# A change to a kernel

A Trainium2 kernel in Tile. Each change is traced through the code before it is run; then its result is given, and at the end why.

## The inputs

From the reference program:

~~~python
D_MODEL = 2048
BATCH = 1
SEQ = 512
DEPTH = 1
CHUNK = 64
N_LEFT_CHUNKS = 8
BAND = (N_LEFT_CHUNKS + 1) * CHUNK
CONV_CH = D_MODEL
CONV_WIDTH = 31
N_HEADS = 16
HEAD_DIM = 128
ATTN_W = N_HEADS * HEAD_DIM
MAX_REL = 128
N_REL = (CHUNK - 1) + MAX_REL + 1
PEER_HEADS = 8
PEER_KEYS = 128
N_EXPERTS = PEER_KEYS * PEER_KEYS
PEER_QDIM = 256
PEER_HALF = PEER_QDIM // 2
PEER_TOPK = 16
TOKEN_BLOCK = 128
EPS = 1e-6
IN_COLS = 2 * CONV_CH + 3 * ATTN_W + 2 * D_MODEL
kernel_name = "hybrid_conv_chunkattn_peer_block"
_drawn_inputs = setup_inputs
def setup_inputs(seed: int = 0) -> dict:
    key = jax.random.key(seed)
    ks = jax.random.split(key, 20)
    L, D, C, A = DEPTH, D_MODEL, CONV_CH, ATTN_W
    nrm = lambda k, shape, s: jax.random.normal(k, shape, jnp.float32) * s
    return {
        "x": nrm(ks[0], (BATCH, SEQ, D), 1.0),
        "norm1_g": 1.0 + nrm(ks[1], (L, D), 0.02),
        "w_in": nrm(ks[2], (L, D, IN_COLS), D ** -0.5),
        "conv_dw_w": nrm(ks[3], (L, CONV_WIDTH, C), CONV_WIDTH ** -0.5),
        "conv_dw_b": nrm(ks[4], (L, C), 0.02),
        "conv_ln_g": 1.0 + nrm(ks[5], (L, C), 0.02),
        "conv_ln_b": nrm(ks[6], (L, C), 0.02),
        "w_conv_out": nrm(ks[7], (L, C, D), C ** -0.5),
        "q_norm_g": 1.0 + nrm(ks[8], (L, HEAD_DIM), 0.02),
        "k_norm_g": 1.0 + nrm(ks[9], (L, HEAD_DIM), 0.02),
        "rel_bias": nrm(ks[10], (L, N_HEADS, N_REL), 0.1),
        "w_attn_o": nrm(ks[11], (L, A, D), A ** -0.5),
        "w_out": nrm(ks[12], (L, D, D), D ** -0.5),
        "norm2_g": 1.0 + nrm(ks[13], (L, D), 0.02),
        "w_query": nrm(ks[14], (L, D, PEER_HEADS * PEER_QDIM), D ** -0.5),
        "sub_keys_1": nrm(ks[15], (L, PEER_KEYS, PEER_HALF), PEER_HALF ** -0.5),
        "sub_keys_2": nrm(ks[16], (L, PEER_KEYS, PEER_HALF), PEER_HALF ** -0.5),
        "expert_u": nrm(ks[17], (L, N_EXPERTS, D), D ** -0.5),
        "expert_v": nrm(ks[18], (L, N_EXPERTS, D), PEER_HEADS ** -0.5),
    }
def setup_inputs(seed=0):
    import zlib
    import numpy as np
    out = dict(_drawn_inputs(seed))
    spreads = {}
    factors = {'norm1_g': 3.075,
     'conv_ln_g': 12.421,
     'conv_ln_b': 13.484,
     'q_norm_g': 8.0,
     'k_norm_g': 8.0,
     'rel_bias': 11.011,
     'conv_dw_b': 6.433,
     'norm2_g': 5.171}
    for name, (base, spread) in spreads.items():
        noise = np.random.default_rng([zlib.crc32(name.encode()), seed]).standard_normal(out[name].shape)
        drawn = base * np.exp(spread * noise) if base else spread * noise
        out[name] = __import__('jax').numpy.asarray(drawn.astype(out[name].dtype))
    for name, factor in factors.items():
        out[name] = (out[name] * factor).astype(out[name].dtype)
    return out
~~~

## The kernel

This version passes the check below. Parts that the changes do not touch are left out, as marked.

~~~python
from collections import deque
from contextlib import ExitStack
import numpy as np
import concourse.bass as bass
import concourse.tile as tile
import concourse.bacc as bacc
from concourse import mybir
from concourse.bass_utils import run_bass_kernel_spmd
from concourse.masks import make_identity
F32 = mybir.dt.float32
F32R = mybir.dt.float32r
BF16 = mybir.dt.bfloat16
F16 = mybir.dt.float16
U32 = mybir.dt.uint32
U16 = mybir.dt.uint16
AF = mybir.ActivationFunctionType
ALU = mybir.AluOpType
AX = mybir.AxisListType
PSUM = bass.MemoryType.PSUM
DRAM = bass.MemoryType.DRAM
P = 128
T = 512
D = 2048
KG = 4
NH = 16
TAPS = 31
PAD = TAPS - 1
EPS = 1e-6
NEG = -1e30
LOW = -3e38
SCALE = 128 ** -0.5
PH = 8
TK = 16
ND = 384
NB = ND // 32
GS = 2.0 ** 15
UPB = 8
BUD_B = 6.0
BUD_C = 3.0
BUD_I = 7.0
BUD_K = 2.6
SGB = 2
GRATE = 1.05
V_G1, V_G2, V_DWB, V_LNG, V_LNB = 0, 16, 32, 48, 64
V_DW = 80
V_QG = V_DW + 16 * TAPS
V_KG = V_QG + 1
V_N = V_KG + 1
class Net:
    def __init__(self, nc, tc, A):
        self.nc, self.tc, self.A = nc, tc, A
        self.bg = deque()
        self.gq = deque()
        self.gacc, self.grate = 0.0, GRATE
        self.subs = []
    def push(self, cost, fn):
        self.bg.append((cost, fn))
    def run_bg(self, budget):
        while self.bg and budget > 0:
            c, fn = self.bg.popleft()
            fn()
            budget -= c
    def add(self, src, ncol, mm, pre=None, post=None, budget=8.0):
        self.subs.append((src, ncol, mm, pre, post, budget))
    def run(self):
# ... lines 66 to 68 left out
        def pieces(i):
            return [(k, k + 1) for k in range(4)] if i == 0 else [(0, 4)]
        def load(i):
            src, ncol = self.subs[i][:2]
            raw = self.wp.tile([P, 4, ncol], F32, tag="raw", name="raw", bufs=3)
            for a, b in pieces(i):
                nc.sync.dma_start(raw[:, a:b, :], src[:, a:b, :])
            raws[i] = raw
        def split(i):
            raw = raws.pop(i)
            ncol = self.subs[i][1]
            hi = self.wp.tile([P, 4, ncol], F32R, tag="whi", name="whi", bufs=2)
            lo = self.wp.tile([P, 4, ncol], F32R, tag="wlo", name="wlo", bufs=2)
            for a, b in pieces(i):
                nc.scalar.copy(hi[:, a:b, :], raw[:, a:b, :])
                self.last = nc.vector.tensor_tensor(lo[:, a:b, :], raw[:, a:b, :], hi[:, a:b, :].bitcast(F32), op=ALU.subtract)
            splits[i] = (hi, lo)
        load(0)
        for i in range(n):
# ... lines 88 to 95 left out
            if i + 1 < n:
                split(i + 1)
            mm(*splits.pop(i))
            if post:
                post()
            self.run_bg(budget)
            self.gacc = min(self.gacc + self.grate, 3.0)
            while self.gq and self.gacc >= 1.0:
                self.gq.popleft()()
                self.gacc -= 1.0
        self.run_bg(1e9)
    def after_split(self, ins, wait=False):
        self.tc.add_manual_dep(getattr(ins, "ins", ins), getattr(self.last, "ins", self.last).name,
                               mybir.DependencyInfo(mybir.DependencyClass.Sync if wait
                                                    else mybir.DependencyClass.NoSync, mybir.DependencyReason.DATA),
                               reason="pace")
    def mm3(self, out, w, a, start, stop):
        nc = self.nc
        (wh, wl), (ah, al) = w, a
        nc.tensor.matmul(out, wh, ah, start=start, stop=False)
        nc.tensor.matmul(out, wh, al, start=False, stop=False)
        nc.tensor.matmul(out, wl, ah, start=False, stop=stop)
def build(nc, tc, A):
    N = Net(nc, tc, A)
    es = ExitStack()
    cst = es.enter_context(tc.tile_pool(name="cst", bufs=1))
    wp = N.wp = es.enter_context(tc.tile_pool(name="wp", bufs=2))
    actp = es.enter_context(tc.tile_pool(name="actp", bufs=8))
    psa = es.enter_context(tc.tile_pool(name="psa", bufs=4, space=PSUM))
    psx = es.enter_context(tc.tile_pool(name="psx", bufs=2, space=PSUM))
    drp = es.enter_context(tc.tile_pool(name="drp", bufs=1, space=DRAM))
    def act_tile(name):
        return actp.tile([P, 4, T], F32R, tag="act", name=name, bufs=8)
    vec = cst.tile([P, V_N], F32, name="vec")
    nc.gpsimd.dma_start(vec, A["vec"])
    ident = cst.tile([P, P], F32, name="ident")
    make_identity(nc, ident)
    ones = cst.tile([P, P], F32, name="ones")
    nc.vector.memset(ones, 1.0 / D)
    def vcol(o, k):
        return vec[:, o + k:o + k + 1]
    u2_d = [drp.tile([P, 4, T], F32, name=f"u2d{k}") for k in range(KG)]
    sg_d = [drp.tile([P, 4, T], F32, name=f"sgd{c}") for c in range(8)]
    o_d = [drp.tile([P, 4, T], F32, name=f"od{k}") for k in range(KG)]
    x1_d = [drp.tile([P, 4, T], F32, name=f"x1d{k}") for k in range(KG)]
    x3_d = drp.tile([P, 4, T], F32, name="x3_d")
    ge_d = [drp.tile([P, 4, ND], F32, name=f"ged{g}") for g in range(32)]
    g_d = drp.tile([32, P, NB, 4, 32], F32, name="g_d")
    def rsqrt(new, src, n, scale=1.0):
        v, a, r = new("rv"), new("ra"), new("rr")
        nc.vector.tensor_scalar(v, src, scale, EPS, op0=ALU.mult, op1=ALU.add)
        nc.scalar.activation(a, v, AF.Ln)
        nc.scalar.activation(r, a, AF.Exp, scale=-0.5)
        nc.vector.tensor_tensor(a, r, r, op=ALU.mult)
        nc.vector.scalar_tensor_tensor(a, v, -0.5, a, op0=ALU.mult, op1=ALU.mult)
        nc.vector.scalar_tensor_tensor(r, a, 1.5, r, op0=ALU.add, op1=ALU.mult)
        return r
    def split_into(hi, lo, src):
        nc.scalar.copy(hi, src)
        nc.vector.tensor_tensor(lo, src, hi.bitcast(F32), op=ALU.subtract)
    def split_act(src, name):
        hi, lo = act_tile(name + "h"), act_tile(name + "l")
        split_into(hi, lo, src)
        return hi, lo
    def split_scaled(src4, goff, kg, name):
        hi, lo = act_tile(name + "h"), act_tile(name + "l")
        for k in range(4):
            g = vcol(goff, kg * 4 + k)
            nc.scalar.activation(hi[:, k, :], src4[:, k, :], AF.Copy, scale=g)
            nc.vector.scalar_tensor_tensor(lo[:, k, :], src4[:, k, :], g, hi[:, k, :].bitcast(F32),
                                           op0=ALU.mult, op1=ALU.subtract)
        return hi, lo
    def resplit(src4, goff, kg, rinv, new, name, n=T, extra=None):
        hi, lo = act_tile(name + "h"), act_tile(name + "l")
        for k in range(4):
            t = new("rstmp")
            nc.vector.scalar_tensor_tensor(t, src4[:, k, :], vcol(goff, kg * 4 + k), rinv,
                                           op0=ALU.mult, op1=ALU.mult)
            split_into(hi[:, k, :n], lo[:, k, :n], t[:, :n])
            if extra:
                extra(k, t)
        return hi, lo
    def add_fm(src, act, evac, nchunk, pre=None, post=None, budget=8.0, n=T):
        st = {}
        for c in range(nchunk):
            for kg in range(KG):
                def mm(hi, lo, c=c, kg=kg):
                    if kg == 0:
                        st[c] = [psa.tile([P, T], F32, tag="acc", name="acc", bufs=4) for _ in range(4)]
                    ah, al = act(c, kg)
                    for ct in range(4):
                        acc = st[c][ct]
                        sl = slice(ct * P, ct * P + P)
                        for k in range(4):
                            N.mm3(acc[:, :n], (hi[:, k, sl], lo[:, k, sl]), (ah[:, k, :n], al[:, k, :n]),
                                  kg == 0 and k == 0, kg == 3 and k == 3)
                        if kg == 3:
                            evac(c, ct, acc)
                N.add(src(c, kg).rearrange("p (k n) -> p k n", k=4), T, mm, (lambda c=c, kg=kg: pre(c, kg)) if pre else None,
                      (lambda c=c, kg=kg: post(c, kg)) if post else None, budget)
    S = {}
    esB = ExitStack()
    cvp = esB.enter_context(tc.tile_pool(name="cvp", bufs=1))
    esX = ExitStack()
    xp = esX.enter_context(tc.tile_pool(name="xp", bufs=1, side="right"))
    def xtmp(name):
        return xp.tile([P, T], F32, tag="xt", name=name, bufs=5)
    xs = []
    for kg in range(KG):
        t = xp.tile([P, 4, T], F32, name=f"x{kg}")
# ... lines 206 to 213 left out
    def pre_b(c, kg):
        if c == 0:
            if kg == 0:
                hx.append(split_scaled(xs[0], V_G1, 0, "xg"))
                for k in range(1, KG):
                    nc.scalar.dma_start(xs[k], A["xT"][k].rearrange("p (k t) -> p k t", k=4))
            if kg < 3:
                hx.append(split_scaled(xs[kg + 1], V_G1, kg + 1, "xg"))
    def squares(kg):
        for k in range(4):
            if kg == 0 and k == 0:
                nc.scalar.activation(ssa, xs[0][:, 0, :], AF.Square)
            else:
                sq = xtmp("sqa")
                nc.scalar.activation(sq, xs[kg][:, k, :], AF.Square)
                nc.vector.tensor_tensor(ssa, ssa, sq, op=ALU.add)
    usum = cvp.tile([P, T], F32, name="usum")
    def evac_b(c, ct, acc):
# ... lines 232 to 236 left out
        if not val:
            s = cvp.tile([P, T], F32, tag="sig", name="sig", bufs=4)
# ... lines 239 to 241 left out
        u = cvp.tile([P, T + PAD], F32, tag="upad", name="upad", bufs=UPB)
# ... lines 243 to 246 left out
        def taps(a, b):
            if a == 0:
                r["a"] = cvp.tile([P, T], F32, tag="cacc", name="cacc", bufs=2)
# ... lines 250 to 255 left out
            if b == TAPS:
                if ch == 0:
                    nc.vector.tensor_copy(usum, r["a"])
                else:
                    nc.vector.tensor_tensor(usum, usum, r["a"], op=ALU.add)
                nc.gpsimd.dma_start(u2_d[ch // 4][:, ch % 4, :], r["a"])
        for a in range(0, TAPS, 4):
            b = min(a + 4, TAPS)
            N.push(0.6 * (b - a), lambda a=a, b=b: taps(a, b))
    def post_b(c, kg):
        if c == 0:
            if kg == 2:
                squares(2)
                squares(3)
                ssp = psx.tile([P, T], F32, tag="aux", name="ssp", bufs=2)
                nc.tensor.matmul(ssp, ones, ssa, start=True, stop=True)
                S["rinv"] = rsqrt(xtmp, ssp, T)
            elif kg < 2:
                squares(kg)
        if c == 1:
            S["hn"].append(resplit(xs[kg], V_G1, kg, S["rinv"], xtmp, "h"))
    add_fm(lambda c, kg: A["wfm"][c * 4 + kg], lambda c, kg: (hx if c < 2 else S["hn"])[kg],
           evac_b, 8, pre=pre_b, post=post_b, budget=BUD_B)
    esC = ExitStack()
    def pre_c(h, kg):
        if h == 0 and kg == 0:
            esX.close()
            S["at"] = esC.enter_context(tc.tile_pool(name="at", bufs=1, side="right"))
    def attn_stages(h, qk, vh, vl):
        at = S["at"]
        L = {}
        def s0():
            tb = at.tile([P, T], F32, tag="tb", name="tb", bufs=2)
            nc.gpsimd.dma_start(tb, A["rel"][h])
            nc.vector.memset(tb[0:64, 448:512], NEG)
            L["tb"] = tb
            st = at.tile([P, 8], F32, tag="st", name="st", bufs=2)
            jk = at.tile([P, P], F32, tag="jk", name="jk", bufs=2)
            for j in range(8):
                nc.scalar.activation(jk, qk[:, j, :], AF.Square, accum_out=st[:, j:j + 1])
            r = rsqrt(lambda nm: at.tile([P, 8], F32, tag=nm, name=nm, bufs=2), st, 8, scale=1.0 / 128)
            nc.vector.tensor_tensor(qk, qk, r.unsqueeze(2).to_broadcast([P, 8, P]), op=ALU.mult)
        def s1():
            for w, g in ((0, V_QG), (1, V_KG)):
                tr = psx.tile([P, T], F32, tag="aux", name="tr", bufs=2)
                for tt in range(4):
                    nc.tensor.transpose(tr[:, tt * P:tt * P + P], qk[:, tt * 2 + w, :], ident)
                th = at.tile([P, T], F32R, tag=f"th{w}", name="th")
                tl = at.tile([P, T], F32R, tag=f"tl{w}", name="tl")
                nc.scalar.activation(th, tr, AF.Copy, scale=vcol(g, 0))
                nc.vector.scalar_tensor_tensor(tl, tr, vcol(g, 0), th.bitcast(F32),
                                               op0=ALU.mult, op1=ALU.subtract)
                L[w] = (th, tl)
        def off(i):
            return P * (i * (i + 1) // 2)
        def s2():
            (qh, ql), (kh, kl) = L[0], L[1]
            sc = at.tile([P, 10 * P], F32, tag="sc", name="sc")
            mx = at.tile([P, 4], F32, tag="mx", name="mx", bufs=2)
            sm = at.tile([P, 4], F32, tag="sm", name="sm", bufs=2)
            for i in range(4):
                n = (i + 1) * P
                ps = psx.tile([P, T], F32, tag="sps", name="sps", bufs=2)
                sl = slice(i * P, i * P + P)
                N.mm3(ps[:, :n], (qh[:, sl], ql[:, sl]), (kh[:, :n], kl[:, :n]), True, True)
                s = sc[:, off(i):off(i) + n]
                nc.vector.scalar_tensor_tensor(s, ps[:, :n], SCALE, L["tb"][:, 384 - 128 * i:T],
                                               op0=ALU.mult, op1=ALU.add)
                nc.vector.tensor_reduce(mx[:, i:i + 1], s, axis=AX.X, op=ALU.max, negate=True)
                nc.scalar.activation(s, s, AF.Exp, bias=mx[:, i:i + 1], accum_out=sm[:, i:i + 1])
            nc.vector.reciprocal(sm, sm)
# ... lines 327 to 330 left out
        def s3():
            sc = L["sc"]
            pth = at.tile([P, 10 * P], F32R, tag="pth", name="pth")
            ptl = at.tile([P, 10 * P], F32R, tag="ptl", name="ptl")
            o = 0
            L["pt"] = []
            for kt in range(4):
                n = (4 - kt) * P
                tr = psx.tile([P, T], F32, tag="aux", name="trp", bufs=2)
                for qt in range(kt, 4):
                    nc.tensor.transpose(tr[:, (qt - kt) * P:(qt - kt + 1) * P],
                                        sc[:, off(qt) + kt * P:off(qt) + kt * P + P], ident)
                split_into(pth[:, o:o + n], ptl[:, o:o + n], tr[:, :n])
                L["pt"].append((pth[:, o:o + n], ptl[:, o:o + n]))
                o += n
        def s4():
            ps = psx.tile([P, T], F32, tag="sps", name="ops", bufs=2)
            for kt in range(4):
                N.mm3(ps[:, kt * P:T], (vh[:, kt, :], vl[:, kt, :]), L["pt"][kt], kt == 0, kt == 3)
            ot = at.tile([P, T], F32, tag="ot", name="ot", bufs=2)
            nc.scalar.copy(ot, ps)
            nc.gpsimd.dma_start(o_d[h // 4][:, h % 4, :], ot)
        return [s0, s1, s2, s3, s4]
    pend = deque()
    def add_c():
        st = {}
        for h in range(NH):
            for kg in range(KG):
                def mm(hi, lo, h=h, kg=kg):
                    at = S["at"]
                    if kg == 0:
                        st["acc"] = [psa.tile([P, T], F32, tag="acc", name="acc", bufs=4) for _ in range(4)]
                    if kg == 3:
                        st["qk"] = at.tile([P, 8, P], F32, tag="qk", name="qk", bufs=2)
                        st["vh"] = at.tile([P, 4, P], F32R, tag="vh", name="vh", bufs=2)
                        st["vl"] = at.tile([P, 4, P], F32R, tag="vl", name="vl", bufs=2)
                    ah, al = S["hn"][kg]
                    for tt in range(4):
                        acc = st["acc"][tt]
                        sl = slice(tt * P, tt * P + P)
                        for k in range(4):
                            N.mm3(acc[:, :384], (ah[:, k, sl], al[:, k, sl]), (hi[:, k, :], lo[:, k, :]),
                                  kg == 0 and k == 0, kg == 3 and k == 3)
                        if kg == 3:
                            nc.scalar.copy(st["qk"][:, 2 * tt:2 * tt + 2, :],
                                           acc[:, :256].rearrange("p (j d) -> p j d", j=2))
                            split_into(st["vh"][:, tt, :], st["vl"][:, tt, :], acc[:, 256:384])
                def post(h=h, kg=kg):
                    if pend:
                        pend.popleft()()
                    if kg == 3:
                        ss = attn_stages(h, st["qk"], st["vh"], st["vl"])
                        ss[0]()
                        pend.extend(ss[1:])
                N.add(A["wqkv"][h * 4 + kg].rearrange("p (k n) -> p k n", k=4), 384, mm, lambda h=h, kg=kg: pre_c(h, kg), post, BUD_C)
    add_c()
    esL, esH = ExitStack(), ExitStack()
    esS = ExitStack()
    def fl(name):
        return S["fl"].tile([P, 4, T], F32, tag="fl", name=name, bufs=4)
    def t2(name, dt=F32):
        return S["smp"].tile([P, T], dt, tag="t2", name=name, bufs=8)
    def pre_d(c, kg):
        if kg == 0 and c == 0:
            while pend:
                pend.popleft()()
            N.run_bg(1e9)
            mup = psx.tile([P, T], F32, tag="aux", name="mup", bufs=2)
            nc.tensor.matmul(mup, ones, usum, start=True, stop=True)
            esC.close()
            esB.close()
            S["fl"] = esL.enter_context(tc.tile_pool(name="fl", bufs=4))
            S["smp"] = esS.enter_context(tc.tile_pool(name="smp", bufs=8, side="right"))
            mu = t2("mu")
            nc.scalar.copy(mu, mup)
            S["s"] = []
            for kk in range(KG):
                t = fl("s")
                nc.gpsimd.dma_start(t, u2_d[kk])
                S["s"].append(t)
            acc = t2("lnacc")
            def stats(kk, k):
                t = S["s"][kk][:, k, :]
                nc.vector.tensor_tensor(t, t, mu, op=ALU.subtract)
                if kk == 0 and k == 0:
                    nc.scalar.activation(acc, t, AF.Square)
                else:
                    q = t2("sq")
                    nc.scalar.activation(q, t, AF.Square)
                    nc.vector.tensor_tensor(acc, acc, q, op=ALU.add)
            def rstd():
                vp = psx.tile([P, T], F32, tag="aux", name="vp", bufs=2)
                nc.tensor.matmul(vp, ones, acc, start=True, stop=True)
                S["rstd"] = rsqrt(t2, vp, T)
            def swish(kk, k):
                t = S["s"][kk][:, k, :]
                nc.vector.tensor_tensor(t, t, S["rstd"], op=ALU.mult)
                i = kk * 4 + k
                nc.scalar.activation(t, t, AF.Silu, bias=vcol(V_LNB, i), scale=vcol(V_LNG, i))
            for i in range(16):
                N.push(1.2, lambda i=i: stats(i // 4, i % 4))
            N.push(4.0, rstd)
            for i in range(16):
                N.push(0.6, lambda i=i: swish(i // 4, i % 4))
    def evac_d(c, ct, acc):
        g = t2("go")
        nc.scalar.activation(g, acc, AF.Sigmoid)
        nc.gpsimd.dma_start(sg_d[c][:, ct, :], g)
    def post_split(key, src, nchunk):
        def post(c, kg):
            if c == nchunk - 1:
                if kg == 0:
                    S[key] = []
                S[key].append(split_act(src(kg), key))
        return post
    add_fm(lambda c, kg: A["wfm"][(8 + c) * 4 + kg], lambda c, kg: S["hn"][kg], evac_d, 8,
           pre=pre_d, post=post_split("sa", lambda kg: S["s"][kg], 8), budget=4.0)
    def gate_in(c, ct):
        g = t2("gi")
        nc.gpsimd.dma_start(g, sg_d[c][:, ct, :])
        return g
    def pre_e(c, kg):
        if kg == 0:
            if c == 0:
                S["fh"] = esH.enter_context(tc.tile_pool(name="fh", bufs=4))
                S["mg"] = []
                S["o"] = []
            S["mg"].append(S["fh"].tile([P, 4, T], F32, tag="fh", name="mg", bufs=4))
            t = fl("o")
            nc.gpsimd.dma_start(t, o_d[c])
            S["o"].append(t)
            S["gi"] = [gate_in(c, i) for i in range(4)]
    def evac_e(c, ct, acc):
        nc.vector.tensor_tensor(S["mg"][c][:, ct, :], acc, S["gi"][ct], op=ALU.mult)
    add_fm(lambda c, kg: A["wfm"][(16 + c) * 4 + kg], lambda c, kg: S["sa"][kg], evac_e, 4,
           pre=pre_e, post=post_split("oa", lambda kg: S["o"][kg], 4), budget=4.0)
    def pre_f(c, kg):
        if kg == 0:
            S["gi"] = [gate_in(4 + c, i) for i in range(4)]
    def evac_f(c, ct, acc):
        t = t2("ftmp")
        nc.vector.tensor_tensor(t, acc, S["gi"][ct], op=ALU.mult)
        m = S["mg"][c][:, ct, :]
        nc.vector.tensor_tensor(m, m, t, op=ALU.add)
    def post_f(c, kg):
        if c == 3:
            if kg == 0:
                S["ma"] = []
            S["ma"].append(split_act(S["mg"][kg], "ma"))
    add_fm(lambda c, kg: A["wfm"][(20 + c) * 4 + kg], lambda c, kg: S["oa"][kg], evac_f, 4,
           pre=pre_f, post=post_f, budget=4.0)
    def pre_g(c, kg):
        if kg == 0:
            if c == 0:
                S["x1"] = []
                S["n2"] = t2("n2")
            t = fl("x1")
            nc.gpsimd.dma_start(t, A["xT"][c].rearrange("p (k t) -> p k t", k=4))
            S["x1"].append(t)
    def evac_g(c, ct, acc):
        t = S["x1"][c][:, ct, :]
        nc.vector.tensor_tensor(t, acc, t, op=ALU.add)
        if c == 0 and ct == 0:
            nc.scalar.activation(S["n2"], t, AF.Square)
        else:
            q = t2("sq")
            nc.scalar.activation(q, t, AF.Square)
            nc.vector.tensor_tensor(S["n2"], S["n2"], q, op=ALU.add)
        nc.gpsimd.dma_start(x1_d[c][:, ct, :], t)
    def post_g(c, kg):
        if c == 3:
            if kg == 0:
                S["xa"] = []
            S["xa"].append(split_scaled(S["x1"][kg], V_G2, kg, "xa"))
    add_fm(lambda c, kg: A["wfm"][(24 + c) * 4 + kg], lambda c, kg: S["ma"][kg], evac_g, 4,
           pre=pre_g, post=post_g, budget=4.0)
    kraw = cst.tile([P, 2, P], F32, name="kraw")
    nc.gpsimd.dma_start(kraw, A["keysT"])
    kh = cst.tile([P, 2, P], F32R, name="kh")
    kl = cst.tile([P, 2, P], F32R, name="kl")
    split_into(kh, kl, kraw)
    esP, esR, esQ, esK, esG, esM = (ExitStack() for _ in range(6))
    order = (3, 0, 1, 2)
    def pre_i(c, kg):
        if c == 0 and kg == 0:
            esH.close()
            vp = psx.tile([P, T], F32, tag="aux", name="np2", bufs=2)
            nc.tensor.matmul(vp, ones, S["n2"], start=True, stop=True)
            S["rinv2"] = rsqrt(t2, vp, T)
            pp = S["pp"] = esP.enter_context(tc.tile_pool(name="pp", bufs=1))
            rp = S["rp"] = esR.enter_context(tc.tile_pool(name="rp", bufs=1))
            S["rs"] = esQ.enter_context(tc.tile_pool(name="rs", bufs=1))
            for tt in range(4):
                S["i", tt] = rp.tile([P, 16, TK], U16, name=f"i{tt}")
                S["top", tt] = rp.tile([P, PH, TK], F32, name=f"top{tt}")
                S["flat", tt] = rp.tile([P, PH, TK], U16, name=f"flat{tt}")
            S["a3"] = pp.tile([P, P], F32, name="a3")
    def top16(v, ix, s):
        nc.vector.max(v[:, 0:8], s)
        nc.vector.max_index(ix[:, 0:8], v[:, 0:8], s)
        nc.vector.match_replace(s, v[:, 0:8], s, LOW)
        nc.vector.max(v[:, 8:16], s)
        nc.vector.max_index(ix[:, 8:16], v[:, 8:16], s)
    def push_topk(c):
        rs = S["rs"]
        def halves(tt, j):
            if j == 0:
                S["v", tt] = rs.tile([P, 4, TK], F32, tag="v", name="v", bufs=2)
            top16(S["v", tt][:, j, :], S["i", tt][:, 4 * c + j, :], S["scr", c, tt][:, j, :])
        def cands(tt, j):
            v = S["v", tt]
            h = 2 * c + j
            cd = rs.tile([P, TK, TK], F32, tag="cd", name="cd", bufs=2)
            nc.vector.tensor_tensor(cd, v[:, 2 * j, :].unsqueeze(2).to_broadcast([P, TK, TK]),
                                    v[:, 2 * j + 1, :].unsqueeze(1).to_broadcast([P, TK, TK]), op=ALU.add)
            top16(S["top", tt][:, h, :], S["flat", tt][:, h, :], cd.rearrange("p a b -> p (a b)"))
        for tt in order:
            for j in range(4):
                N.push(1.2, lambda tt=tt, j=j: halves(tt, j))
            for j in range(2):
                N.push(2.2, lambda tt=tt, j=j: cands(tt, j))
    def evac_i(c, ct, acc):
        qf = t2("qf")
        nc.vector.tensor_tensor(qf, acc, S["rinv2"], op=ALU.mult)
        qh = t2("qh", F32R)
        ql = t2("ql", F32R)
        split_into(qh, ql, qf)
        def scores():
            if ct == 0:
                for tt in order:
                    S["scr", c, tt] = S["rs"].tile([P, 4, P], F32, tag="scr", name="scr", bufs=6)
            ps = psx.tile([P, 4, P], F32, tag="sps", name="kps", bufs=2)
            w = ct % 2
            for tt in range(4):
                sl = slice(tt * P, tt * P + P)
                N.mm3(ps[:, tt, :], (qh[:, sl], ql[:, sl]), (kh[:, w, :], kl[:, w, :]), True, True)
            for tt in range(4):
                nc.scalar.copy(S["scr", c, tt][:, ct, :], ps[:, tt, :])
            if ct == 3:
                push_topk(c)
        S.setdefault("scq", []).append(scores)
    def run_scores():
        for fn in S.pop("scq", []):
            fn()
    def post_i(c, kg):
# ... lines 576 to 578 left out
            return
        if kg == 0:
            S["ha"] = []
        xp3 = psx.tile([P, T], F32, tag="aux", name="xp3", bufs=2)
        for k in range(4):
            nc.tensor.transpose(xp3[:, k * P:(k + 1) * P], S["x1"][kg][:, k, ND:T], ident)
        xt = t2("xt3")
        nc.scalar.copy(xt, xp3)
        nc.gpsimd.dma_start(x3_d[:, kg, :], xt)
        hp3 = psx.tile([P, T], F32, tag="aux", name="hp3", bufs=2)
        def extra(k, t):
            nc.tensor.transpose(hp3[:, k * P:(k + 1) * P], t[:, ND:T], ident)
        S["ha"].append(resplit(S["x1"][kg], V_G2, kg, S["rinv2"], t2, "ha", n=ND, extra=extra))
        if kg == 0:
            S["h3"] = fl("h3")
        nc.scalar.copy(S["h3"][:, kg, :], hp3)
    add_fm(lambda c, kg: A["wfm"][(28 + c) * 4 + kg], lambda c, kg: S["xa"][kg], evac_i, 4,
           pre=pre_i, post=post_i, budget=BUD_I)
    io16 = cst.tile([P, TK], F32, name="io16")
    nc.gpsimd.iota(io16, pattern=[[1, TK]], base=0, channel_multiplier=0, allow_small_or_imprecise_dtypes=True)
    io16b = cst.tile([P, TK], BF16, name="io16b")
    nc.vector.tensor_copy(io16b, io16)
    io128f = cst.tile([P, P], F32, name="io128f")
    nc.gpsimd.iota(io128f, pattern=[[1, P]], base=0, channel_multiplier=0, allow_small_or_imprecise_dtypes=True)
    io128 = cst.tile([P, P], F16, name="io128")
    nc.vector.tensor_copy(io128, io128f)
    def push_route(tt):
        rp, pp = S["rp"], S["pp"]
        R = {}
        def gates():
            g = (pp if tt == 3 else rp).tile([P, PH, TK], F32, tag="g3" if tt == 3 else "g", name="g")
            sm = rp.tile([P, PH], F32, tag="gs", name="gs")
# ... lines 611 to 619 left out
        def decode(w, h0, h1):
            if h0 == 0:
                pos = rp.tile([P, PH, TK], U16, tag="pos", name="pos")
# ... lines 623 to 626 left out
                R["pb"] = rp.tile([P, PH, TK], BF16, tag="pb", name="pb")
                nc.vector.tensor_copy(R["pb"], pos)
                R["ib"] = rp.tile([P, PH, TK], BF16, tag="ib", name="ib")
                nc.vector.tensor_copy(R["ib"], S["i", tt].rearrange("p (h w) a -> p h w a", w=2)[:, :, w, :])
                R["e", w] = rp.tile([P, PH, TK], F32, tag=f"e{w}", name="e")
            for h in range(h0, h1):
                eq = rp.tile([P, TK, TK], BF16, tag="eq", name="eq", bufs=2)
                nc.vector.tensor_tensor(eq, R["pb"][:, h, :].unsqueeze(2).to_broadcast([P, TK, TK]),
                                        io16b.unsqueeze(1).to_broadcast([P, TK, TK]), op=ALU.is_equal)
                nc.vector.tensor_tensor(eq, eq, R["ib"][:, h, :].unsqueeze(1).to_broadcast([P, TK, TK]), op=ALU.mult)
                nc.vector.tensor_reduce(R["e", w][:, h, :], eq, axis=AX.X, op=ALU.add)
        def index():
            ix = rp.tile([P, P], F32, tag="ixf", name="ixf")
            nc.vector.scalar_tensor_tensor(ix, R["e", 0].rearrange("p h k -> p (h k)"), 128.0,
                                           R["e", 1].rearrange("p h k -> p (h k)"), op0=ALU.mult, op1=ALU.add)
            S["ix"] = pp.tile([P, P], U32, name="ix")
            nc.vector.tensor_copy(S["ix"], ix)
            push_gather()
        def turn():
            tr = psx.tile([P, T], F32, tag="aux", name="trr", bufs=2)
            for j, t in enumerate((R["g"], R["e", 0], R["e", 1])):
                nc.tensor.transpose(tr[:, j * P:(j + 1) * P], t.rearrange("p h k -> p (h k)"), ident)
            ft = rp.tile([P, 4, P], F32, tag="ft", name="ft")
            nc.vector.tensor_copy(ft[:, 1:3, :], tr[:, P:3 * P].rearrange("p (j t) -> p j t", j=2))
            g = rp.tile([P, P], F32, tag="gr", name="gr")
            nc.vector.tensor_scalar(g, tr[:, 0:P], GS, None, op0=ALU.mult)
            b = rp.tile([P, P], F16, tag="gb", name="gb")
            nc.vector.tensor_copy(b, g)
            nc.vector.tensor_copy(ft[:, 0, :], b)
            nc.vector.tensor_tensor(g, g, ft[:, 0, :], op=ALU.subtract)
            nc.vector.tensor_copy(b, g)
            nc.vector.tensor_copy(ft[:, 3, :], b)
            R["ft"] = ft
        def onehots(t4):
# ... lines 661 to 663 left out
            if "kp" not in S:
                esQ.close()
                S["kp"] = esK.enter_context(tc.tile_pool(name="kp", bufs=1, side="right"))
            if t4 % 8 == 0:
                S["sg"] = [S["kp"].tile([P, 64, 32], F32, tag="sg", name="sg", bufs=SGB) for _ in range(2)]
            ps = psx.tile([P, 4, P], F32, tag="sps", name="gps", bufs=2)
            for i in range(4):
                t = t0 + i
                oh = rp.tile([P, 3, P], F16, tag="oh", name="oh", bufs=4)
                nc.vector.tensor_scalar(oh[:, 2, :], io128, ft[:, 2, t:t + 1], None, op0=ALU.is_equal)
                for j, a in enumerate((0, 3)):
                    nc.vector.tensor_scalar(oh[:, j, :], io128, ft[:, 1, t:t + 1], ft[:, a, t:t + 1],
                                            op0=ALU.is_equal, op1=ALU.mult)
                for j in range(2):
                    nc.tensor.matmul(ps[:, i, :], oh[:, 2, :], oh[:, j, :], start=j == 0, stop=j == 1)
            q = (t4 % 8) * 4
            for hf in range(2):
                nc.scalar.activation(S["sg"][hf][:, :, q:q + 4].rearrange("p e t -> p t e"),
                                     ps[:, :, hf * 64:hf * 64 + 64], AF.Copy, scale=1.0 / GS)
            if t4 % 8 == 7:
                for hf in range(2):
# ... lines 685 to 697 left out
    def push_gather():
        tiles = {}
        def fetch(i):
            t = fl("gat")
            src, s = (A["u"], i) if i < P else (A["v"], i - P)
            ins = nc.gpsimd.indirect_dma_start(
                out=t.rearrange("p a b -> p (a b)"), out_offset=None, in_=src,
                in_offset=bass.IndirectOffsetOnAxis(ap=S["ix"][:, s:s + 1], axis=0))
            N.after_split(ins, True)
            tiles[i] = t
        def step(i):
            if i == 0:
                fetch(0)
                fetch(1)
            if i == P:
                S["y3"] = fl("y3")
                nc.gpsimd.dma_start(S["y3"], x3_d)
            if i + 2 < 2 * P:
                fetch(i + 2)
            t = tiles.pop(i)
            if i < P:
                N.after_split(nc.vector.scalar_tensor_tensor(t, t, 1.0, S["h3"], op0=ALU.mult, op1=ALU.mult,
                                                             accum_out=S["a3"][:, i:i + 1]))
                if i == P - 1:
                    w3 = S["w3"] = S["pp"].tile([P, P], F32, name="w3")
                    nc.scalar.activation(w3, S["a3"], AF.Gelu)
                    nc.vector.tensor_tensor(w3, w3, S["g3"].rearrange("p h k -> p (h k)"), op=ALU.mult)
            else:
                N.after_split(nc.vector.scalar_tensor_tensor(S["y3"], t, S["w3"][:, i - P:i - P + 1], S["y3"],
                                                             op0=ALU.mult, op1=ALU.add))
        for i in range(2 * P):
            N.gq.append(lambda i=i: step(i))
    def pre_k(c, kg):
        if c == 31 and kg == 1:
            N.run_bg(1e9)
            start_m()
    def evac_k(c, ct, acc):
        if c == 31:
            if ct == 0:
                S["ge"] = S["mp"].tile([P, 4, ND], F32, tag="gg", name="gel", bufs=3)
            ge = S["ge"][:, ct, :]
        else:
            ge = S["gp"].tile([P, ND], F32, tag="ge", name="ge", bufs=3)
        nc.scalar.activation(ge, acc[:, :ND], AF.Gelu)
        nc.gpsimd.dma_start(ge_d[c][:, ct, :], ge)
    def post_k(c, kg):
        if c == 0 and kg == 0:
            run_scores()
            esS.close()
            S["gp"] = esG.enter_context(tc.tile_pool(name="gp", bufs=1, side="right"))
            for tt in order:
                push_route(tt)
        if c == 31 and kg >= 2:
            wprep(kg - 2)
# ... lines 752 to 754 left out
    def start_m():
        esK.close()
        esG.close()
        esR.close()
        mp = S["mp"] = esM.enter_context(tc.tile_pool(name="mp", bufs=1, side="right"))
        S["y"] = []
        for kk in range(KG):
            t = mp.tile([P, 4, ND], F32, name=f"y{kk}")
            nc.gpsimd.dma_start(t, x1_d[kk][:, :, :ND])
            S["y"].append(t)
        wload(0)
    def wload(g):
        gt = S["mp"].tile([P, NB, 4, 32], F32, tag="gg", name="gt", bufs=3)
        nc.gpsimd.dma_start(gt, g_d[g])
        ge = S["mp"].tile([P, 4, ND], F32, tag="gg", name="gel", bufs=3)
        nc.gpsimd.dma_start(ge, ge_d[g])
        wts["r", g] = (gt, ge)
    def wprep(g):
        if ("r", g) not in wts:
            wload(g)
        gt, ge = wts.pop(("r", g))
        v = ge.rearrange("p b (a t) -> p a b t", a=NB)
        nc.vector.tensor_tensor(v, v, gt, op=ALU.mult)
        hi, lo = act_tile("wh"), act_tile("wl")
        split_into(hi[:, :, :ND], lo[:, :, :ND], ge)
        wts[g] = (hi, lo)
    def add_m():
        st = {}
        for q in range(16):
            for dc in range(4):
                for gg in range(2):
                    def mm(hi, lo, q=q, dc=dc, gg=gg):
                        if gg == 0:
                            st["acc"] = [psa.tile([P, T], F32, tag="acc", name="acc", bufs=4) for _ in range(4)]
                        wh, wl = wts[2 * q + gg]
                        for dt in range(4):
                            acc = st["acc"][dt]
                            sl = slice(dt * P, dt * P + P)
                            for b in range(4):
                                N.mm3(acc[:, :ND], (hi[:, b, sl], lo[:, b, sl]), (wh[:, b, :ND], wl[:, b, :ND]),
                                      gg == 0 and b == 0, gg == 1 and b == 3)
                            if gg == 1:
                                y = S["y"][dc][:, dt, :]
                                nc.vector.tensor_tensor(y, acc[:, :ND], y, op=ALU.add)
                                if q == 15:
                                    nc.scalar.dma_start(A["out"][dc, :, dt * ND:(dt + 1) * ND], y)
                    def post(q=q, dc=dc, gg=gg):
                        i = dc * 2 + gg
                        if q < 15:
                            if i in (0, 3):
                                wload(2 * q + 2 + i // 3)
                            if i in (2, 5):
                                wprep(2 * q + 2 + i // 3)
                    src = A["v"][(2 * q + gg) * T:(2 * q + gg + 1) * T, dc * T:(dc + 1) * T]
                    N.add(src.rearrange("(b p) n -> p b n", p=P), T, mm, None, post)
    add_m()
    N.run()
# ... lines 812 to 820 left out
    def cols(v):
        return v.reshape(16, P).T
    def fm(w):
        n = w.shape[1] // T
        return w.reshape(KG, 4, P, n, T).transpose(3, 0, 2, 1, 4).reshape(n * KG, P, 4 * T)
# ... lines 826 to 842 left out
def kernel(**inputs):
    arrays = pack(inputs)
    nc = bacc.Bacc("TRN2", target_bir_lowering=False, num_devices=1)
    A = {k: nc.dram_tensor(k, a.shape, mybir.dt.from_np(a.dtype), kind="ExternalInput").ap()
         for k, a in arrays.items()}
    A["out"] = nc.dram_tensor("out", (KG, P, 4 * ND), F32, kind="ExternalOutput").ap()
    A["out3"] = nc.dram_tensor("out3", (P, D), F32, kind="ExternalOutput").ap()
    with tile.TileContext(nc) as tc:
        build(nc, tc, A)
    r = run_bass_kernel_spmd(nc, [arrays], core_ids=[0])
    y = np.asarray(r.results[0]["out"]).reshape(KG, P, 4, ND).transpose(3, 0, 2, 1).reshape(ND, D)
    return np.concatenate([y, np.asarray(r.results[0]["out3"])], axis=0).reshape(1, T, D)
~~~

## The check

Each version is built for the chip and then run in the instruction-level simulator with its race detector on. The run must end, and the outputs must be finite and agree with the reference within bounds. A version can fail by a data race, a semaphore race, a deadlock, NaN or inf, wrong values, a read of memory that it has not written, or a refusal by the build. The simulator fills memory that was never written with NaN and refuses most reads of bytes that still belong to an earlier tile. Tile gives a tile its slot at its first write; tiles of one tag take their slots in the order in which the code first writes them, while other ready work may be reordered; a deadlock over slots is found when the kernel is built. The race detector takes semaphore waits and drains, with what follows from them, as order. Queue order serves between TensorE's matmuls and transposes, except in the row-tile case below; on another engine it does not order a compute instruction's write after an earlier compute instruction's read, whatever the distance. It also counts as data races, when nothing orders them, two engines on one PSUM bank and 32-partition quadrant, reads included; two matmuls from different row tiles of one tiling mode into one bank and quadrant; and two Pool instructions in which different Q7 cores both read or both write the same 16 partitions, the cores being counted from each operand's start partition. A wait on an engine's compute instruction covers its earlier compute instructions. Most reads of SBUF or PSUM bytes last written under another tensor's name are refused, padding included.

## Change 1, to the kernel above

~~~diff
--- before.py
+++ after.py
@@ -104,6 +104,20 @@
                 self.gq.popleft()()
                 self.gacc -= 1.0
         self.run_bg(1e9)
+    def mm_sub(self, parts, first, last, evac, swap=False):
+        nc = self.nc
+        def mm(out, w, a, **kw):
+            nc.tensor.matmul(out, *((a, w) if swap else (w, a)), **kw)
+        for w, a, out in parts:
+            for k in range(4):
+                (wh, _), (ah, al) = w(k), a(k)
+                mm(out, wh, ah, start=first and k == 0, stop=False)
+                mm(out, wh, al, start=False, stop=False)
+        for i, (w, a, out) in enumerate(parts):
+            for k in range(4):
+                mm(out, w(k)[1], a(k)[0], start=False, stop=last and k == 3)
+            if last:
+                evac(i)
     def after_split(self, ins, wait=False):
         self.tc.add_manual_dep(getattr(ins, "ins", ins), getattr(self.last, "ins", self.last).name,
                                mybir.DependencyInfo(mybir.DependencyClass.Sync if wait
@@ -121,8 +135,8 @@
     cst = es.enter_context(tc.tile_pool(name="cst", bufs=1))
     wp = N.wp = es.enter_context(tc.tile_pool(name="wp", bufs=2))
     actp = es.enter_context(tc.tile_pool(name="actp", bufs=8))
-    psa = es.enter_context(tc.tile_pool(name="psa", bufs=4, space=PSUM))
-    psx = es.enter_context(tc.tile_pool(name="psx", bufs=2, space=PSUM))
+    psa = es.enter_context(tc.tile_pool(name="psa", bufs=5, space=PSUM))
+    psx = es.enter_context(tc.tile_pool(name="psx", bufs=3, space=PSUM))
     drp = es.enter_context(tc.tile_pool(name="drp", bufs=1, space=DRAM))
     def act_tile(name):
         return actp.tile([P, 4, T], F32R, tag="act", name=name, bufs=8)
@@ -181,16 +195,11 @@
             for kg in range(KG):
                 def mm(hi, lo, c=c, kg=kg):
                     if kg == 0:
-                        st[c] = [psa.tile([P, T], F32, tag="acc", name="acc", bufs=4) for _ in range(4)]
+                        st[c] = [psa.tile([P, T], F32, tag="acc", name="acc", bufs=5) for _ in range(4)]
                     ah, al = act(c, kg)
-                    for ct in range(4):
-                        acc = st[c][ct]
-                        sl = slice(ct * P, ct * P + P)
-                        for k in range(4):
-                            N.mm3(acc[:, :n], (hi[:, k, sl], lo[:, k, sl]), (ah[:, k, :n], al[:, k, :n]),
-                                  kg == 0 and k == 0, kg == 3 and k == 3)
-                        if kg == 3:
-                            evac(c, ct, acc)
+                    N.mm_sub([(lambda k, ct=ct: (hi[:, k, ct * P:ct * P + P], lo[:, k, ct * P:ct * P + P]),
+                               lambda k: (ah[:, k, :n], al[:, k, :n]), st[c][ct][:, :n]) for ct in range(4)],
+                             kg == 0, kg == 3, lambda ct: evac(c, ct, st[c][ct]))
                 N.add(src(c, kg).rearrange("p (k n) -> p k n", k=4), T, mm, (lambda c=c, kg=kg: pre(c, kg)) if pre else None,
                       (lambda c=c, kg=kg: post(c, kg)) if post else None, budget)
     S = {}
@@ -267,7 +276,7 @@
             if kg == 2:
                 squares(2)
                 squares(3)
-                ssp = psx.tile([P, T], F32, tag="aux", name="ssp", bufs=2)
+                ssp = psx.tile([P, T], F32, tag="aux", name="ssp", bufs=3)
                 nc.tensor.matmul(ssp, ones, ssa, start=True, stop=True)
                 S["rinv"] = rsqrt(xtmp, ssp, T)
             elif kg < 2:
@@ -297,7 +306,7 @@
             nc.vector.tensor_tensor(qk, qk, r.unsqueeze(2).to_broadcast([P, 8, P]), op=ALU.mult)
         def s1():
             for w, g in ((0, V_QG), (1, V_KG)):
-                tr = psx.tile([P, T], F32, tag="aux", name="tr", bufs=2)
+                tr = psx.tile([P, T], F32, tag="aux", name="tr", bufs=3)
                 for tt in range(4):
                     nc.tensor.transpose(tr[:, tt * P:tt * P + P], qk[:, tt * 2 + w, :], ident)
                 th = at.tile([P, T], F32R, tag=f"th{w}", name="th")
@@ -315,7 +324,7 @@
             sm = at.tile([P, 4], F32, tag="sm", name="sm", bufs=2)
             for i in range(4):
                 n = (i + 1) * P
-                ps = psx.tile([P, T], F32, tag="sps", name="sps", bufs=2)
+                ps = psx.tile([P, T], F32, tag="aux", name="sps", bufs=3)
                 sl = slice(i * P, i * P + P)
                 N.mm3(ps[:, :n], (qh[:, sl], ql[:, sl]), (kh[:, :n], kl[:, :n]), True, True)
                 s = sc[:, off(i):off(i) + n]
@@ -336,7 +345,7 @@
             L["pt"] = []
             for kt in range(4):
                 n = (4 - kt) * P
-                tr = psx.tile([P, T], F32, tag="aux", name="trp", bufs=2)
+                tr = psx.tile([P, T], F32, tag="aux", name="trp", bufs=3)
                 for qt in range(kt, 4):
                     nc.tensor.transpose(tr[:, (qt - kt) * P:(qt - kt + 1) * P],
                                         sc[:, off(qt) + kt * P:off(qt) + kt * P + P], ident)
@@ -344,7 +353,7 @@
                 L["pt"].append((pth[:, o:o + n], ptl[:, o:o + n]))
                 o += n
         def s4():
-            ps = psx.tile([P, T], F32, tag="sps", name="ops", bufs=2)
+            ps = psx.tile([P, T], F32, tag="aux", name="ops", bufs=3)
             for kt in range(4):
                 N.mm3(ps[:, kt * P:T], (vh[:, kt, :], vl[:, kt, :]), L["pt"][kt], kt == 0, kt == 3)
             ot = at.tile([P, T], F32, tag="ot", name="ot", bufs=2)
@@ -359,22 +368,20 @@
                 def mm(hi, lo, h=h, kg=kg):
                     at = S["at"]
                     if kg == 0:
-                        st["acc"] = [psa.tile([P, T], F32, tag="acc", name="acc", bufs=4) for _ in range(4)]
+                        st["acc"] = [psa.tile([P, T], F32, tag="acc", name="acc", bufs=5) for _ in range(4)]
                     if kg == 3:
                         st["qk"] = at.tile([P, 8, P], F32, tag="qk", name="qk", bufs=2)
                         st["vh"] = at.tile([P, 4, P], F32R, tag="vh", name="vh", bufs=2)
                         st["vl"] = at.tile([P, 4, P], F32R, tag="vl", name="vl", bufs=2)
                     ah, al = S["hn"][kg]
-                    for tt in range(4):
+                    def evac(tt):
                         acc = st["acc"][tt]
-                        sl = slice(tt * P, tt * P + P)
-                        for k in range(4):
-                            N.mm3(acc[:, :384], (ah[:, k, sl], al[:, k, sl]), (hi[:, k, :], lo[:, k, :]),
-                                  kg == 0 and k == 0, kg == 3 and k == 3)
-                        if kg == 3:
-                            nc.scalar.copy(st["qk"][:, 2 * tt:2 * tt + 2, :],
-                                           acc[:, :256].rearrange("p (j d) -> p j d", j=2))
-                            split_into(st["vh"][:, tt, :], st["vl"][:, tt, :], acc[:, 256:384])
+                        nc.scalar.copy(st["qk"][:, 2 * tt:2 * tt + 2, :],
+                                       acc[:, :256].rearrange("p (j d) -> p j d", j=2))
+                        split_into(st["vh"][:, tt, :], st["vl"][:, tt, :], acc[:, 256:384])
+                    N.mm_sub([(lambda k: (hi[:, k, :], lo[:, k, :]),
+                               lambda k, tt=tt: (ah[:, k, tt * P:tt * P + P], al[:, k, tt * P:tt * P + P]),
+                               st["acc"][tt][:, :384]) for tt in range(4)], kg == 0, kg == 3, evac, swap=True)
                 def post(h=h, kg=kg):
                     if pend:
                         pend.popleft()()
@@ -395,7 +402,7 @@
             while pend:
                 pend.popleft()()
             N.run_bg(1e9)
-            mup = psx.tile([P, T], F32, tag="aux", name="mup", bufs=2)
+            mup = psx.tile([P, T], F32, tag="aux", name="mup", bufs=3)
             nc.tensor.matmul(mup, ones, usum, start=True, stop=True)
             esC.close()
             esB.close()
@@ -419,7 +426,7 @@
                     nc.scalar.activation(q, t, AF.Square)
                     nc.vector.tensor_tensor(acc, acc, q, op=ALU.add)
             def rstd():
-                vp = psx.tile([P, T], F32, tag="aux", name="vp", bufs=2)
+                vp = psx.tile([P, T], F32, tag="aux", name="vp", bufs=3)
                 nc.tensor.matmul(vp, ones, acc, start=True, stop=True)
                 S["rstd"] = rsqrt(t2, vp, T)
             def swish(kk, k):
@@ -514,7 +521,7 @@
     def pre_i(c, kg):
         if c == 0 and kg == 0:
             esH.close()
-            vp = psx.tile([P, T], F32, tag="aux", name="np2", bufs=2)
+            vp = psx.tile([P, T], F32, tag="aux", name="np2", bufs=3)
             nc.tensor.matmul(vp, ones, S["n2"], start=True, stop=True)
             S["rinv2"] = rsqrt(t2, vp, T)
             pp = S["pp"] = esP.enter_context(tc.tile_pool(name="pp", bufs=1))
@@ -559,7 +566,7 @@
             if ct == 0:
                 for tt in order:
                     S["scr", c, tt] = S["rs"].tile([P, 4, P], F32, tag="scr", name="scr", bufs=6)
-            ps = psx.tile([P, 4, P], F32, tag="sps", name="kps", bufs=2)
+            ps = psx.tile([P, 4, P], F32, tag="aux", name="kps", bufs=3)
             w = ct % 2
             for tt in range(4):
                 sl = slice(tt * P, tt * P + P)
@@ -568,7 +575,10 @@
                 nc.scalar.copy(S["scr", c, tt][:, ct, :], ps[:, tt, :])
             if ct == 3:
                 push_topk(c)
-        S.setdefault("scq", []).append(scores)
+        q = S.setdefault("scq", [])
+        q.append(scores)
+        if len(q) > 2:
+            q.pop(0)()
     def run_scores():
         for fn in S.pop("scq", []):
             fn()
@@ -579,13 +589,13 @@
             return
         if kg == 0:
             S["ha"] = []
-        xp3 = psx.tile([P, T], F32, tag="aux", name="xp3", bufs=2)
+        xp3 = psx.tile([P, T], F32, tag="aux", name="xp3", bufs=3)
         for k in range(4):
             nc.tensor.transpose(xp3[:, k * P:(k + 1) * P], S["x1"][kg][:, k, ND:T], ident)
         xt = t2("xt3")
         nc.scalar.copy(xt, xp3)
         nc.gpsimd.dma_start(x3_d[:, kg, :], xt)
-        hp3 = psx.tile([P, T], F32, tag="aux", name="hp3", bufs=2)
+        hp3 = psx.tile([P, T], F32, tag="aux", name="hp3", bufs=3)
         def extra(k, t):
             nc.tensor.transpose(hp3[:, k * P:(k + 1) * P], t[:, ND:T], ident)
         S["ha"].append(resplit(S["x1"][kg], V_G2, kg, S["rinv2"], t2, "ha", n=ND, extra=extra))
@@ -643,7 +653,7 @@
             nc.vector.tensor_copy(S["ix"], ix)
             push_gather()
         def turn():
-            tr = psx.tile([P, T], F32, tag="aux", name="trr", bufs=2)
+            tr = psx.tile([P, T], F32, tag="aux", name="trr", bufs=3)
             for j, t in enumerate((R["g"], R["e", 0], R["e", 1])):
                 nc.tensor.transpose(tr[:, j * P:(j + 1) * P], t.rearrange("p h k -> p (h k)"), ident)
             ft = rp.tile([P, 4, P], F32, tag="ft", name="ft")
@@ -666,7 +676,7 @@
                 S["kp"] = esK.enter_context(tc.tile_pool(name="kp", bufs=1, side="right"))
             if t4 % 8 == 0:
                 S["sg"] = [S["kp"].tile([P, 64, 32], F32, tag="sg", name="sg", bufs=SGB) for _ in range(2)]
-            ps = psx.tile([P, 4, P], F32, tag="sps", name="gps", bufs=2)
+            ps = psx.tile([P, 4, P], F32, tag="aux", name="gps", bufs=3)
             for i in range(4):
                 t = t0 + i
                 oh = rp.tile([P, 3, P], F16, tag="oh", name="oh", bufs=4)
@@ -785,19 +795,16 @@
                 for gg in range(2):
                     def mm(hi, lo, q=q, dc=dc, gg=gg):
                         if gg == 0:
-                            st["acc"] = [psa.tile([P, T], F32, tag="acc", name="acc", bufs=4) for _ in range(4)]
+                            st["acc"] = [psa.tile([P, T], F32, tag="acc", name="acc", bufs=5) for _ in range(4)]
                         wh, wl = wts[2 * q + gg]
-                        for dt in range(4):
-                            acc = st["acc"][dt]
-                            sl = slice(dt * P, dt * P + P)
-                            for b in range(4):
-                                N.mm3(acc[:, :ND], (hi[:, b, sl], lo[:, b, sl]), (wh[:, b, :ND], wl[:, b, :ND]),
-                                      gg == 0 and b == 0, gg == 1 and b == 3)
-                            if gg == 1:
-                                y = S["y"][dc][:, dt, :]
-                                nc.vector.tensor_tensor(y, acc[:, :ND], y, op=ALU.add)
-                                if q == 15:
-                                    nc.scalar.dma_start(A["out"][dc, :, dt * ND:(dt + 1) * ND], y)
+                        def evac(dt):
+                            y = S["y"][dc][:, dt, :]
+                            nc.vector.tensor_tensor(y, st["acc"][dt][:, :ND], y, op=ALU.add)
+                            if q == 15:
+                                nc.scalar.dma_start(A["out"][dc, :, dt * ND:(dt + 1) * ND], y)
+                        N.mm_sub([(lambda b, dt=dt: (hi[:, b, dt * P:dt * P + P], lo[:, b, dt * P:dt * P + P]),
+                                   lambda b: (wh[:, b, :ND], wl[:, b, :ND]), st["acc"][dt][:, :ND])
+                                  for dt in range(4)], gg == 0, gg == 1, evac)
                     def post(q=q, dc=dc, gg=gg):
                         i = dc * 2 + gg
                         if q < 15:
~~~

### Trace

1. Hunks in order.
- New `mm_sub`: a first pass issues `wh*ah` and `wh*al` for all four parts. A second pass issues `wl*ah` per part, with `evac(i)` after each part when `last`.
- Pools: `psa` bufs 4 to 5, `psx` bufs 2 to 3.
- `add_fm`: tag `acc` bufs 5, matmuls through `mm_sub`, `evac(c, ct, st[c][ct])`.
- `ssp`, `tr`, `trp`, `mup`, `vp`, `np2`, `xp3`, `hp3`, `trr`: tag `aux`, bufs 2 to 3.
- `sps`, `ops`, `kps`, `gps`: tag `sps` becomes `aux`, bufs 3.
- `add_c`: `mm_sub(..., swap=True)`, evacuation into `qk`, `vh`, `vl` moved into `evac(tt)`.
- `evac_i`: `scores` is queued, and the oldest runs once `len(q) > 2`.
- `add_m`: `mm_sub` with `gg == 0`, `gg == 1`, `evac(dt)`.

2. PSUM space. Each `[P, T]` F32 tile is 512 x 4 = 2048 bytes, one bank; `[P, 4, P]` F32 is also 2048 bytes, so tag `aux` keeps one size. Before: acc 4 + aux 2 + sps 2 = 8 banks. After: acc 5 + aux 3 = 8 banks, 16384 bytes, exactly the limit. Does a `sps` tag survive and add banks? The printed kernel has four uses (`sps`, `ops`, `kps`, `gps`) and the diff renames all four. Parts of `run`, `onehots`, `push_route` and the tail of `build` are left out. On the printed lines the total is 8.

3. Flags in `mm_sub`. For kg=0, part ct: k=0 `start=first and k == 0` is True on `wh, ah`; the remaining seven first-pass matmuls have start False. The second pass adds four more with start False. Four groups are now interleaved: does a later start clear an earlier group's bits? The Trainium skill, "PSUM — Partial Sum Buffer", states that a first matmul clears the written-bits of the bank holding its output only. Each `acc` is a separate bank-sized tile, so part 1's start leaves part 0's bits set. For kg=1, 2 no start and no stop. For kg=3 `stop=last and k == 3` falls on the last matmul into each bank. Count per bank: 4 kg x 12 = 48, equal to the old 16 x 3.

4. Operands. In `add_fm`, `w(k)` gives `(hi, lo)` column blocks and `a(k)` gives `(ah, al)`: products hi·ah, hi·al, lo·ah, as in `mm3`. `ct=ct` binds per part; `ah`, `al`, `n`, `c` belong to the call. In `add_c` the old products were (ah, hi), (ah, lo), (al, hi) with the activation stationary. With `swap`: `matmul(out, ah, wh)`, `matmul(out, al, wh)`, `matmul(out, ah, wl)`. These are the same three, with stationary `[128,128]`, moving `[128,384]`, out `[:, :384]`. In `add_m`: stationary `hi[:, b, dt*P:...]`, moving `wh[:, b, :ND]`, out `[:, :ND]`, 24 matmuls per bank with the start at gg=0, b=0. Only the order of the fp32 additions moves.

5. Evacuation order. `evac(i)` is traced after part i's last matmul and, of the `acc` banks, reads only bank i, while TensorE's second pass continues into bank i+1. Different banks, so no collision. In `add_c` ScalarE reads `acc[:, :256]`, then `split_into` has ScalarE and VectorE read `acc[:, 256:384]`; the VectorE read takes `hi` from the ScalarE copy, and a wait on that copy covers the earlier one. `st["acc"]` is read in `evac` during the same `mm` call, before any rebinding.

6. Tag `acc` with 5 slots. Chunk 0 takes four slots. Chunk 1's first tile takes the fifth, and its second waits for the release of chunk 0's ct=0 tile, whose reader was traced earlier. In the last chunk the pattern is the same. Every release depends on earlier-traced work, so no cycle forms.

7. Tag `aux` with 3 slots, live tiles. `s1`: two `tr`, each read at once. `s2`: i=0..3, each `ps` read by the `scalar_tensor_tensor` in the same trip, and the fourth waits for the first. `s3`, `s4`, `turn` and `onehots` read their tile within the function. `ssp`, `vp`, `np2` are read by the next line, and `mup` by the copy into `mu` a few lines on, with no `aux` tile between. In `post_i`, `xp3` is copied at once, and `hp3` is live across `resplit`, which takes no `aux` tile. No tile outlives its function, so merging the tags cannot starve a slot. A new tile in a reused bank starts with `start=True` or a transpose: `ops` at kt=0 covers `[:, 0:T]`; `kps` and `gps` start each column block and finish it before the next start.

8. Early `scores`, tag `t2` with 8 slots. Lines 576 to 578 of `post_i`, before its `return`, are left out. Long-lived tile: `rinv2`, the `rr` tile. One chunk from an empty queue: ct=0 takes qf, qh0, ql0; qf is released after the subtract. After ct=1: rinv2 + 4 = 5 held. ct=2 takes three more, peak 8, then qf is released and `scores` 0 frees two, leaving 5. ct=3 peaks at 8, then `scores` 1 runs, leaving 5. Should two closures stay queued into the next chunk, each `evac_i` again enters with 5 and peaks at 8. The peak fits exactly, and each wait is on earlier-traced readers. In `post_i` at c=3, kg=3: 5 held plus `xt3` and `rstmp` tiles, each released by its own readers, cycling through 3 free slots.

9. Queue order. `q.pop(0)` is first-in first-out, and `run_scores` drains the rest in order. So ct=0 creates `S["scr", c, tt]` before ct=1..3 write into them, and ct=3 calls `push_topk(c)` after all four `[:, ct, :]` writes. `halves` therefore reads only written bytes. `kh`, `kl` are written at build time by `split_into(kh, kl, kraw)`, and `S["rs"]` exists from `pre_i(0, 0)`.

10. Tag `scr`, 6 slots, 4 tiles a chunk. `scores` 0 of chunk c+1 now runs inside the kg=3 `mm`. The copy loop writes tt=0..3, so its third tile needs a release from chunk c. Are chunk c's readers traced by then? The queued cost is 4 x (4 x 1.2 + 2 x 2.2) = 36.8, or 9.2 per tt. In the latest case `push_topk(c)` is reached at `evac_i(c+1, 1)`, one evacuation before `scores` 0 of c+1, with no `run_bg` between. Then `halves` of chunk c would be traced after the new writes. Those are VectorE ops that need only chunk c's tiles and free `v` and `cd` slots; the build would succeed only by moving them ahead. That case requires that nothing calls `run_scores` within phase i, which the left-out lines decide. With a drain by `post_i(c+1, 0)`, `run_bg(7.0)` runs after kg=0, 1, 2. From an empty queue each call uses up at least its budget, so at least 21 is spent, two full tt (18.4) are read, and two slots are free beside the two spare. That is four slots for four tiles in chunk 1; a later chunk starts behind what the earlier ones left in the queue.

11. TensorE neighbours. The `scores` matmuls now sit between second-pass parts. They write an `aux` bank, not an open `acc` bank, with full 128-row operands, so no row tiles are involved. They wait on `qh`, `ql` of two evacuations earlier, already traced.

12. Weighing. Flags, operands and bank counts close on printed lines. The tight places are 8 of 8 banks, 8 of 8 `t2` slots and the `scr` slots. The riskiest new access is the early `scores`, closed for `t2` by `if len(q) > 2: q.pop(0)()` and for data by the queue order. A slot deadlock on `scr` is the remaining possible fault, not shown certain by printed lines. The forecast is a pass.

Verdict before the run: it passes the check (chance of passing: 80 in 100).

### Result

The version passed the check.

## Why change 1 passed

A near version deadlocked:

~~~text
DeadlockException: Deadlock detected!
Tile qh_14970 (needed by I-14972, InstTensorCopy from kernel.py::168) is waiting for a slot of tag 't2' of pool 'smp' (bufs=8); all of that tag's slots are held by qf_14968, qh_14940, qh_14950, qh_14960, ql_14941, ql_14951, ql_14961, rr_13335.
Tile whi_15401 (needed by I-15403, InstTensorCopy from kernel.py::83) is waiting for a slot of tag 'whi' (without tag= or offset=, a tile's tag is its name) of pool 'wp' (bufs=2); all of that tag's slots are held by whi_15253, whi_15320.
[cut]
~~~

From that version to this one:

~~~diff
--- before.py
+++ after.py
@@ -576,5 +576,8 @@
             if ct == 3:
                 push_topk(c)
-        S.setdefault("scq", []).append(scores)
+        q = S.setdefault("scq", [])
+        q.append(scores)
+        if len(q) > 2:
+            q.pop(0)()
     def run_scores():
         for fn in S.pop("scq", []):
~~~

The change holds because the early call to `scores` bounds the live tiles of tag `t2` (`bufs=8`). Each `evac_i` takes `qf`, `qh` and `ql`; `qh` and `ql` stay held until their `scores` closure has read them, and `S["rinv2"]`, the `rr` tile of `rsqrt`, stays held throughout. With `if len(q) > 2: q.pop(0)()` at most two closures are pending on entry: 1 + 4 = 5 held, plus three new tiles, 8.

The near version only appends. Its message lists the holders: `rr_13335`, three `qh`, three `ql` and `qf_14968`, 1 + 6 + 1 = 8, while `qh_14970` needs a ninth. These are likely ct=0..2 pending and ct=3 entering. The readers that free slots are `scores` matmuls traced after the whole `mm`; `qf` waits on `qh_14970` itself. The `whi` wait is likely a consequence.

The rule comes from the message and the check: a slot returns only after its readers run, and a cycle is found at build.

The append-only line also stands in the original passing kernel. There `kps` has its own tag `sps`, so the scheduler could likely move ready `scores` matmuls ahead. Change 1 puts `kps` into `aux`, where it comes after the `xp3` and `hp3` of `post_i` whenever `run_scores` drains after them, as it does in `post_k`. The first write of `hp3` needs an `rstmp` tile of `t2`, which comes after `qh_14970`, so the `scores` matmuls cannot move ahead and the cycle closes. This holds if the stuck chunk is c=3, which the message does not name; the original's protection is inferred, not run. The simulator pass settles nothing about the chip.

The trace in hindsight. Step 8 decided it: its count for `t2`, 5 held on entry and a peak of 8 against `bufs=8`, recounts correctly, and the near version's message shows the ninth tile that `q.pop(0)()` avoids. Step 7 draws one false inference: that no tile outlives its function does not show that merging the tags is safe, because the order within `aux` can hold `kps` behind `hp3`, which waits on `t2`. The early `scores` call avoids that in this version. Step 2 rested on left-out lines for the absence of another `sps` tile; the build's acceptance settles that the banks fit. Step 10 rested on the left-out lines of `post_i` for where `run_scores` drains; the result settles that `scr` does not deadlock, but not which of its two cases holds. The trace did not ask how the original kernel survived the append-only queue.

To carry over. When evacuated tiles wait for readers in a deferred queue, and a change merges the tag that those readers write with another, count the tiles of the evacuated tiles' own tag held at the last evacuation, long-lived ones included, against `bufs`. Check that a printed line drains the queue before that count is exceeded.
